# A change to a kernel

A Trainium2 kernel in Tile. Each change is traced through the code before it is run; then its result is given, and at the end why.

## The inputs

From the reference program:

~~~python
D_MODEL = 1024
BATCH = 1
SEQ = 256
DEPTH = 2
HEAD_DIM = 64
ROPE_THETA = 10000.0
GRID_W = 64
Q_BLOCK = 128
EPS = 1e-6
NEG_INF = -1e30
DA_HEADS = 4
GQ_HEADS = 8
GQ_KV = 2
DIL_GROUPS = ((128, 1), (512, 4), (2048, 16))
DIL_HEADS = 8
WIN_BLOCK = 64
NA_HEADS = 8
NA_ROWS = 8
NA_COLS = 16
NA_QC = 16
NA_KC_BLK = NA_QC + NA_COLS
N_BRANCH = 4
BRANCH_W = 512
D_FF = 2816
CONV_W = 3
A_QK = DA_HEADS * 2 * HEAD_DIM
A_V = DA_HEADS * 2 * HEAD_DIM
B_Q = GQ_HEADS * HEAD_DIM
B_KV = GQ_KV * HEAD_DIM
C_QKV = len(DIL_GROUPS) * DIL_HEADS * HEAD_DIM
D_QKV = NA_HEADS * HEAD_DIM
GATE_W = N_BRANCH * D_MODEL
PART_SIZES = (A_QK, A_QK, A_V, B_Q, B_KV, B_KV, C_QKV, C_QKV, C_QKV, D_QKV, D_QKV, D_QKV, GATE_W)
N_IN = sum(PART_SIZES)
kernel_name = 'hybrid_gated_mixer_encoder'
_drawn_inputs = setup_inputs
def setup_inputs(seed: int = 0) -> dict:
    key = jax.random.key(seed)
    ks = jax.random.split(key, 16)
    def nrm(k, shape, scale):
        return jax.random.normal(k, shape, jnp.float32) * scale
    return {
        'x': nrm(ks[0], (BATCH, SEQ, D_MODEL), 1.0),
        'norm1_g': 1.0 + nrm(ks[1], (DEPTH, D_MODEL), 0.02),
        'w_in': nrm(ks[2], (DEPTH, D_MODEL, N_IN), D_MODEL ** -0.5),
        'qk_g': 1.0 + nrm(ks[3], (DEPTH, N_BRANCH, 2, HEAD_DIM), 0.02),
        'lam': nrm(ks[4], (DEPTH, 4, HEAD_DIM), 0.1),
        'subln_g': 1.0 + nrm(ks[5], (DEPTH, 2 * HEAD_DIM), 0.02),
        'rpb': nrm(ks[6], (DEPTH, NA_HEADS, 2 * NA_ROWS - 1, 2 * NA_COLS - 1), 0.1),
        'w_branch': nrm(ks[7], (DEPTH, N_BRANCH, BRANCH_W, D_MODEL), BRANCH_W ** -0.5),
        'w_out': nrm(ks[8], (DEPTH, D_MODEL, D_MODEL), D_MODEL ** -0.5),
        'norm2_g': 1.0 + nrm(ks[9], (DEPTH, D_MODEL), 0.02),
        'w_up': nrm(ks[10], (DEPTH, D_MODEL, 2 * D_FF), D_MODEL ** -0.5),
        'conv_w': nrm(ks[11], (DEPTH, CONV_W, 2 * D_FF), CONV_W ** -0.5),
        'conv_b': nrm(ks[12], (DEPTH, 2 * D_FF), 0.02),
        'w_down': nrm(ks[13], (DEPTH, D_FF, D_MODEL), D_FF ** -0.5),
    }
def setup_inputs(seed=0):
    import zlib
    import numpy as np
    out = dict(_drawn_inputs(seed))
    spreads = {}
    factors = {'qk_g': 3.715, 'subln_g': 4.483, 'rpb': 4.034, 'norm2_g': 2.8, 'conv_b': 2.818}
    for name, (base, spread) in spreads.items():
        noise = np.random.default_rng([zlib.crc32(name.encode()), seed]).standard_normal(out[name].shape)
        drawn = base * np.exp(spread * noise) if base else spread * noise
        out[name] = jnp.asarray(drawn.astype(out[name].dtype))
    for name, factor in factors.items():
        out[name] = (out[name] * factor).astype(out[name].dtype)
    return out
~~~

## The kernel

This version passes the check below. Parts that the changes do not touch are left out, as marked.

~~~python
import math
from contextlib import ExitStack
import numpy as np
import concourse.bass as bass
import concourse.tile as tile
from concourse import mybir
from concourse.masks import make_identity
F32 = mybir.dt.float32
F32R = mybir.dt.float32r
AF = mybir.ActivationFunctionType
ALU = mybir.AluOpType
AX = mybir.AxisListType
DM = 1024
S = 256
DEPTH = 2
HD = 64
DFF = 2816
N_IN = 12544
EPS = 1e-6
BIG = 1e30
AQ, AK, AV, BQ, BKV, CQ, CK, CV, DQ, DK, DV, GATES = (
    0, 512, 1024, 1536, 2048, 2304, 3840, 5376, 6912, 7424, 7936, 8448)
MA, MB, MC, MD = range(4)
LOAD_AHEAD = 3
def constants():
# ... lines 26 to 28 left out
    def angles(pos, dim):
        inv = np.float32(10000.0) ** (-(np.arange(0, dim, 2, dtype=np.float32) / np.float32(dim)))
        return (pos.astype(np.float32)[..., None] * inv.astype(np.float32)).astype(np.float32)
    def half_split(a):
        c, s = np.cos(a), np.sin(a)
        return np.concatenate([c, c], -1), np.concatenate([-s, s], -1)
# ... lines 35 to 39 left out
    rope[:, 1, 1] = np.concatenate([sr, sc], -1)
    p = np.arange(128)
    cb = 2 * np.arange(2)[None] + p[:, None] // 64
    c = 16 * cb + p[:, None] // 4 % 4 * 4 + p[:, None] // 16 % 4
    kc = np.clip(16 * cb - 8, 0, 32)[..., None] + np.arange(32)
    start = np.clip(c - 8, 0, 48)[..., None]
    maskd = np.where((kc >= start) & (kc < start + 16), 0.0, BIG).astype(np.float32)
    maskc = np.zeros((128, 2, 384), np.float32)
    cls = p // 4 % 4
    same = np.where(cls[:, None] == cls[None, :64], 0.0, BIG)
    for a in range(2):
        maskc[:, a, :256] = np.where(np.abs(tile_tok[:, a][:, None] - tok[None]) <= 64, 0.0, BIG)
        maskc[:64, a, 320:] = same[:64]
        maskc[64:, a, 256:320] = same[64:]
    perm = np.zeros((128, 128), np.float32)
    perm[64 * (p // 64) + 16 * (3 - p % 4) + 15 - (4 * (p // 4 % 4) + p // 16 % 4), p] = 1.0
    return np.concatenate([rope.reshape(128, -1), maskd.reshape(128, -1), perm], 1), maskc
def half(a, t):
    return a[..., t * 128:(t + 1) * 128]
def four(p):
    return p.rearrange("p (k n) -> p k n", k=4)
ORDER = "qD kB kD qB kA vD qA vA gD0 kC1 kC0 qC1 bD0 gD1 vC0 qC0 qC2 bD1 kC2 vC1 vC2 gB0 bB0 gB1 bB1 gA0 bA0 gA1 bA1 gC0 bC0 gC1 bC1"
UNITS = {MD: (11, 0.85), MB: (9.75, 1.1), MA: (22.75, 1.1), MC: (37.5, 0.8)}
class Trunk:
    def __init__(self, tc, ctx, d):
        self.tc, self.nc, self.d = tc, tc.nc, d
        pool = lambda name, bufs, **kw: ctx.enter_context(tc.tile_pool(name=name, bufs=bufs, **kw))
        self.cp = pool("consts", 1)
        self.wp = pool("weights", 5)
        self.ap = pool("acts", 1)
        self.tp = pool("temps", 2)
        self.pp = pool("psum", 1, space=bass.MemoryType.PSUM)
        self.n = 0
        self.pairs = set()
        self.hold = {}
        self.late = set()
        self.jobs = []
        self.sched = {}
    def name(self, s):
        self.n += 1
        return f"{s}_{self.n}"
    def sb(self, pool, tag, shape, dt=F32, bufs=None):
        kw = {} if bufs is None else {"bufs": bufs}
        return pool.tile(shape, dt, tag=tag, name=self.name(tag), **kw)
    def t4(self, shape, dt=F32):
        return self.sb(self.ap, "t4", shape, dt, bufs=16)
    def ps(self, tag, shape=(128, 512)):
        bufs = {"mm": 4, "s": 1, "tp": 2, "o": 1}[tag]
        return self.pp.tile(list(shape), F32, tag=tag, name=self.name(tag), bufs=bufs)
    def small(self, tag, cols, bufs=4):
        return self.sb(self.tp, "sm_" + tag, [128, cols], F32, bufs=bufs)
    def setup(self):
        nc, d = self.nc, self.d
        self.x = self.cp.tile([128, 2, DM], F32, tag="x", name="x")
        self.ident = self.cp.tile([128, 128], F32, tag="ident", name="ident")
        make_identity(nc, self.ident)
        self.mhalf = self.cp.tile([128, 8], F32, tag="mhalf", name="mhalf")
        nc.gpsimd.memset(self.mhalf, -0.5)
        self.cst = self.cp.tile([128, 704], F32, tag="cst", name="cst")
        self.maskc = self.cp.tile([128, 2, 384], F32, tag="maskc", name="maskc")
        self.rope = self.cst[:, :512].rearrange("p (m c t d) -> p m c t d", m=2, c=2, t=2)
        self.maskd = self.cst[:, 512:576].rearrange("p (t k) -> p t k", t=2)
        self.perm = self.cst[:, 576:]
        self.hTh = self.cp.tile([128, 8, S], F32R, tag="hTh", name="hTh")
        self.hTl = self.cp.tile([128, 8, S], F32R, tag="hTl", name="hTl")
        self.tab = self.cp.tile([128, 3, 2, 2, 2, 64], F32, tag="tab", name="tab")
        self.dtab = self.cp.tile([128, 64], F32, tag="dtab", name="dtab")
        self.cwT = self.cp.tile([128, 4, 44], F32, tag="cwT", name="cwT")
    def late_setup(self):
        nc, d = self.nc, self.d
        nc.sync.dma_start(self.cst, d["cst"])
        nc.sync.dma_start(self.maskc, d["maskc"])
    def dram(self, name, offset, ap):
        t = self.d[name]
        return bass.AP(t.tensor, offset, ap)
    def rows(self, name, u, c0, n):
        return self.dram(name, u * DM + c0, [[4 * DM, 16], [64 * DM, 4], [1, n]])
    def load_g(self, l, which):
        g = self.t4([128, DM])
        self.nc.sync.dma_start(g, self.dram(which, l * DM, [[0, 128], [1, DM]]))
        return g
    def rsqrt_mean(self, dst, ss, n):
        nc = self.nc
        nc.gpsimd.tensor_scalar(dst, ss, EPS, None, op0=ALU.add)
        nc.gpsimd.tensor_tensor(dst, dst, self.mhalf[:, :n], ALU.pow)
    def prologue(self, l):
        nc = self.nc
        qkg = self.sb(self.tp, "qn", [128, 512], F32, bufs=3).rearrange("p (m k d) -> p m k d", m=4, k=2)
        nc.sync.dma_start(qkg, self.dram("qk_g", l * 512, [[0, 128], [1, 512]]))
        lam = self.sb(self.tp, "t2", [128, 512], F32, bufs=1)[:, :256].rearrange("p (a d) -> p a d", a=4)
        nc.sync.dma_start(lam, self.dram("lam", l * 256, [[0, 128], [1, 256]]))
        self.sg = self.sb(self.cp, "sg", [128, 1], F32, bufs=2)
        nc.sync.dma_start(self.sg, self.dram("subln_g", l * 128, [[1, 128], [1, 1]]))
        self.lambda_init = 0.8 - 0.6 * math.exp(-0.3 * l)
# ... lines 134 to 148 left out
        nc.vector.scalar_tensor_tensor(self.dtab, qkg[:, MD, 0, :], -0.125, qkg[:, MD, 1, :], op0=ALU.mult, op1=ALU.mult)
        pr = self.sb(self.tp, "lamp", [128, 2, 64], F32, bufs=1)
        lv = lam.rearrange("p (a b) d -> p a b d", b=2)
        nc.vector.tensor_tensor(pr, lv[:, :, 0, :], lv[:, :, 1, :], ALU.mult)
        s2 = self.small("lam", 2, 2)
        nc.vector.tensor_reduce(s2, pr, AX.X, ALU.add)
        nc.scalar.activation(s2, s2, AF.Exp)
        self.neglam = self.sb(self.cp, "neglam", [128, 1], F32, bufs=2)
        nc.vector.tensor_tensor(self.neglam, s2[:, 1:2], s2[:, 0:1], ALU.subtract)
        nc.vector.tensor_scalar(self.neglam, self.neglam, -self.lambda_init, None, op0=ALU.add)
        nc.vector.tensor_scalar(self.sg, self.sg, 1.0 - self.lambda_init, None, op0=ALU.mult)
    def bias_loads(self, l):
        self.braw = []
        for t in range(2):
            raw = self.t4([128, 8, 125])
            for s in range(2):
                cb = 2 * t + s
                off = l * 3720 + 124 + min(max(16 * cb - 8, 0), 32) - 16 * cb
                for r in range(4):
                    self.nc.sync.dma_start(raw[64 * s + 16 * r:64 * s + 16 * r + 16],
                                           self.dram("rpb", off + 31 * r, [[1, 16], [465, 8], [1, 125]]))
            self.braw.append(raw)
    def neigh_bias(self, slots=None):
        self.G = self.sb(self.ap, "G", [128, 2048], F32, bufs=1)
        self.dbias = self.G.rearrange("p (t h k) -> p t h k", t=2, h=8)
        for i in range(4):
            t, h = i // 2, 4 * (i % 2)
            p = self.ps(("s", "tp", "tp", "o")[i])
            self.nc.tensor.matmul(p[:, :500], self.perm, self.braw[t][:, h:h + 4, :], start=True, stop=True)
            if slots is None:
                self.bias_out(p, t, h)
            else:
                self.at(slots + i, 2, lambda p=p, t=t, h=h: self.bias_out(p, t, h, (self.last_split,)))
    def bias_out(self, p, t, h, after=None):
        base, mb = p[:], self.maskd[:, t, :]
        mk = bass.AP(mb.tensor, mb.offset, [mb.ap[0], (0, 4), (4, 8), (1, 4)])
        for j in range(4):
            rows = bass.AP(base.tensor, base.offset + 125 * j, [base.ap[0], (31, 4), (4, 8), (1, 4)])
            out = self.dbias[:, t, h + j, :].rearrange("p (u c r) -> p r c u", u=4, c=8)
            with self.behind(after):
                self.nc.vector.tensor_tensor(out, mk, rows, ALU.subtract)
    def conv_params(self, l):
        nc = self.nc
        raw = self.t4([44, 4, 128])
        nc.sync.dma_start(raw[:, 0:3, :], self.dram("conv_w", l * 3 * 2 * DFF, [[128, 44], [2 * DFF, 3], [1, 128]]))
        nc.sync.dma_start(raw[:, 3, :], self.dram("conv_b", l * 2 * DFF, [[128, 44], [1, 128]]))
        self.cwraw = raw
    def conv_transpose(self):
        p = self.ps("tp")
        for j in range(4):
            self.nc.tensor.transpose(p[:, j * 44:(j + 1) * 44], self.cwraw[:, j, :], self.ident[:44, :44])
        self.nc.vector.tensor_copy(self.cwT, p[:, :176].rearrange("p (j c) -> p j c", j=4))
    def add_jobs(self, *jobs):
        self.jobs.extend(jobs)
    def load(self, j):
        if j >= len(self.jobs):
            return
        job = self.jobs[j]
        job["w"] = self.sb(self.wp, "w", [128, 2048], F32, bufs=3)
        for dst, src in job["src"](job["w"][:]):
            self.nc.sync.dma_start(dst, src)
    def split(self, i):
        j, c = divmod(i, 2)
        if j >= len(self.jobs):
            return
        job = self.jobs[j]
        hi = self.sb(self.wp, "hi", [128, 1024], F32R, bufs=5)
        lo = self.sb(self.wp, "lo", [128, 1024], F32R, bufs=5)
        w = job["w"][:, c * 1024:(c + 1) * 1024]
        self.nc.scalar.copy(hi, w)
        self.last_split = self.nc.vector.tensor_tensor(lo, w, hi[:].bitcast(F32), ALU.subtract).ins
        job.setdefault("hl", []).append((hi, lo))
    def at(self, j, q, fn):
        self.sched.setdefault((j, q), []).append(fn)
    def fat(self, s, fn):
        j = math.floor(s)
        self.at(j, int((s - j) * 4), fn)
# ... lines 226 to 254 left out
    def behind(self, last):
        stack = ExitStack()
        for i in last or ():
            stack.enter_context(self.tc.issue_after(i))
        return stack
    def mm3(self, out, xh, xl, wh, wl, first, last, stationary_w=False):
        mm = self.nc.tensor.matmul
        if stationary_w:
            mm(out, wh, xh, start=first, stop=False)
            mm(out, wl, xh, start=False, stop=False)
            mm(out, wh, xl, start=False, stop=last)
        else:
            mm(out, xh, wh, start=first, stop=False)
            mm(out, xh, wl, start=False, stop=False)
            mm(out, xl, wh, start=False, stop=last)
    def tok_block(self, src, xs, kt0, nkt, tot, out, cols, tile_major=False, local=False):
        steps = [(k, t) for k in range(nkt) for t in range(2)]
        if tile_major:
            steps = [(k, t) for t in range(2) for k in range(nkt)]
        per = len(steps) // 4
        nh = nkt // 2
        def mm(hl, q):
            xh, xl = xs()
            o = out()
            hv, lv = ([hl[h][i].rearrange("p (k n) -> p k n", k=nh) for h in range(len(hl))] for i in range(2))
            todo = steps[q * per:(q + 1) * per]
            if tile_major and isinstance(o[1], tuple) and q >= 2:
                todo = [(k, 1) for k in range(nkt)]
            for k, t in todo:
                kt = kt0 + k
                kx = k if local else kt
                h, lo = hv[k // nh], lv[k // nh]
                parts = [(o[t], 0, cols)] if not isinstance(o[t], tuple) else [(o[t][i], i * cols // 2, cols // 2) for i in range(2)]
                if tile_major and len(parts) == 2:
                    parts = [parts[q - 2]]
                for p, c0, cn in parts:
                    self.mm3(p[:, :cn], half(xh[:, kx, :], t), half(xl[:, kx, :], t), h[:, k % nh, c0:c0 + cn], lo[:, k % nh, c0:c0 + cn], kt == 0, kt == tot - 1)
        return {"src": src, "mm": mm}
    def wsrc(self, name, base, ld, row0, nkt, col0, cols):
        def src(w):
            return [(w.rearrange("p (k n) -> p k n", k=nkt),
                     self.dram(name, base + row0 * ld + col0, [[ld, 128], [128 * ld, nkt], [1, cols]]))]
        return src
    def in_block(self, l, col0, tile_major=False):
        cell = {}
        def out():
            if "o" not in cell:
                cell["o"] = [self.ps("mm"), self.ps("mm")]
            return cell["o"]
        xs = lambda: (self.hTh, self.hTl)
        for h in range(2):
            self.add_jobs(self.tok_block(self.wsrc("w_in", l * DM * N_IN, N_IN, h * 512, 4, col0, 512),
                                         xs, h * 4, 4, 8, out, 512, tile_major=tile_major))
        return cell
    def norm_vec(self, t, g, ss, n):
        nc = self.nc
        rs = self.small("nr", 1)
        nc.vector.tensor_scalar(rs, ss[:, 0:1], ss[:, 1:2], EPS, op0=ALU.add, op1=ALU.add)
        if n == 3:
            nc.vector.tensor_tensor(rs, rs, ss[:, 2:3], ALU.add)
        nc.gpsimd.tensor_tensor(rs, rs, self.mhalf[:, :1], ALU.pow)
        xn = self.t4([128, DM])
        for i in range(2):
            s = slice(i * 512, (i + 1) * 512)
            nc.vector.scalar_tensor_tensor(xn[:, s], self.x[:, t, s], rs[:, 0:1], g[i] if isinstance(g, list) else g[:, s], op0=ALU.mult, op1=ALU.mult)
        return xn
    def norm_tr(self, t, xn, by_token=False):
        for i in range(2):
            p = self.ps("mm")
            for k in range(4):
                self.last_tr = self.nc.tensor.transpose(p[:, k * 128:(k + 1) * 128], xn[:, i * 512 + k * 128:i * 512 + (k + 1) * 128], self.ident).ins
            hl = [a[:, i * 4:i * 4 + 4, :] for a in (self.hTh, self.hTl)]
            if not by_token:
                last = self.evac_split([(four(p), *(half(a, t) for a in hl))])
                continue
            pv = p.rearrange("p (k u c r) -> p u k c r", k=4, u=2, c=16)
# ... lines 331 to 333 left out
    def evac_split(self, parts, scale=None):
        nc = self.nc
        for p, h, lo in parts:
            i0 = nc.scalar.copy(h, p) if scale is None else nc.scalar.activation(h, p, AF.Copy, scale=scale)
        for p, h, lo in parts:
            if scale is None:
                i1 = nc.vector.tensor_tensor(lo, p, h.bitcast(F32), ALU.subtract)
            else:
                i1 = nc.vector.scalar_tensor_tensor(lo, p, scale, h.bitcast(F32), op0=ALU.mult, op1=ALU.subtract)
        return i0.ins, i1.ins
    def sumsq(self, t, cols, ss, i, vector=False):
        junk = self.sb(self.tp, "sq", [128, 512], F32, bufs=1)
        if vector:
            xs = self.x[:, t, cols]
            self.nc.vector.tensor_tensor_reduce(junk[:, :cols.stop - cols.start], xs, xs, 1.0 / DM, 0.0, ALU.mult, ALU.add, ss[:, i:i + 1])
            return
        self.nc.scalar.activation(junk[:, :cols.stop - cols.start], self.x[:, t, cols], AF.Square, scale=1.0 / 32.0,
                                  accum_out=ss[:, i:i + 1])
    def qk_vec(self, p, t, m, k, nh, res):
        nc = self.nc
        w = nh * 64
        sq = self.sb(self.tp, "sq", [128, 512], F32, bufs=1)
        nc.scalar.activation(sq[:, :w], p[:, :w], AF.Square, scale=0.125)
        rs = self.small("qr", 8)
        hv = lambda a: a.rearrange("p (h d) -> p h d", d=64)
        nc.vector.tensor_reduce(rs[:, :nh], hv(sq[:, :w]), AX.X, ALU.add)
        self.rsqrt_mean(rs[:, :nh], rs[:, :nh], nh)
        qn = self.sb(self.tp, "qn", [128, 512], F32, bufs=3)
        nc.vector.tensor_tensor(hv(qn[:, :w]), hv(p[:, :w]), rs[:, :nh].unsqueeze(2).to_broadcast([128, nh, 64]), ALU.mult)
        if m == MD:
# ... lines 364 to 366 left out
        else:
            t2 = self.sb(self.tp, "t2", [128, 512], F32, bufs=1)
            hw = 16 if m == MB else 32
            rv = lambda a: a.rearrange("p (h b w) -> p h b w", b=2, w=hw)
            tv = lambda a: a.rearrange("p (a b w) -> p a b w", b=2, w=hw)
            na = 64 // (2 * hw)
            for a in range(na):
                for b in range(2):
                    o = t2[:, :w].rearrange("p (h a b w) -> p h a b w", a=na, b=2, w=hw)[:, :, a, b, :]
                    i = qn[:, :w].rearrange("p (h a b w) -> p h a b w", a=na, b=2, w=hw)[:, :, a, 1 - b, :]
                    sv = tv(self.tab[:, m, k, 1, t, :])[:, a, b, :]
                    nc.vector.tensor_tensor(o, i, sv.unsqueeze(1).to_broadcast([128, nh, hw]), ALU.mult)
            nc.vector.tensor_tensor(hv(qn[:, :w]), hv(qn[:, :w]),
                                    self.tab[:, m, k, 0, t, :].unsqueeze(1).to_broadcast([128, nh, 64]), ALU.mult)
            nc.vector.tensor_tensor(qn[:, :w], qn[:, :w], t2[:, :w], ALU.add)
        res[t] = qn
    def head_transpose(self, qn):
        p = self.ps("tp")
        for i in range(4):
            self.nc.tensor.transpose(p[:, i * 128:(i + 1) * 128], qn[:, i * 128:(i + 1) * 128], self.ident)
        return p
    def qk_transpose(self, res, t, dst, m, k):
        nc = self.nc
        qn = res[t]
        if m == MB and k == 1:
            p = self.ps("tp")
            dup = self.sb(self.tp, "t2", [128, 512], F32, bufs=1)
            src = qn[:, :128].rearrange("p (g d) -> p g d", g=2).unsqueeze(2).to_broadcast([128, 2, 2, 64])
            nc.vector.tensor_copy(dup[:, :256].rearrange("p (g r d) -> p g r d", g=2, r=2), src)
            for i in range(2):
                nc.tensor.transpose(p[:, i * 128:(i + 1) * 128], dup[:, i * 128:(i + 1) * 128], self.ident)
            self.evac_split([(p[:, :256].rearrange("p (k n) -> p k n", k=2), half(dst[:, 0], t), half(dst[:, 1], t))])
            return
        p = self.head_transpose(qn)
        if m == MD and k == 0:
            src = p.rearrange("p (k u c j) -> p u k c j", k=4, u=2, c=4)
            out = dst.rearrange("p k (c u j) -> p u k c j", c=4, u=4)
            for u in range(2):
                nc.scalar.copy(out[:, 2 * t + u], src[:, u])
            return
        nc.scalar.copy(dst[:, :, t * 128:(t + 1) * 128], p.rearrange("p (k n) -> p k n", k=4))
    def unit(self, u):
        return {"S": lambda: self.score(u), "T": lambda: self.transp(u), "V": lambda: self.pv(u)}
    def dense_score(self, out, st, h, t):
        mm = self.nc.tensor.matmul
        q = half(st["qs"][h % 2][:, h // 2], t)
        if "ks" not in st:
            for i in range(2):
                mm(out, q, st["kT"][0][:, i, h // 4, :], start=i == 0, stop=i == 1)
            return
        r = slice(64 * (h % 2), 64 * (h % 2) + 64)
        mm(out, q, st["ks"][h % 2][:, h // 2, :], start=True, stop=False)
        mm(out, q[r], st["ks"][2][r, h // 2, :], start=False, stop=True)
    def score(self, u):
        nc = self.nc
        m, t = u["m"], u["t"]
        st = u["st"]
        p = self.ps("s")
        e = self.sb(self.tp, "e", [128, 512], F32, bufs=3)
        u["e"] = e
        if "sums" not in st:
            st["sums"] = {}
        if t not in st["sums"]:
            st["sums"][t] = self.small("sums", 8)
        sums = st["sums"][t]
        if m == MC:
            h = u["h"]
            pr, r = h // 2, slice(64 * (h % 2), 64 * (h % 2) + 64)
            self.dense_score(p[:, :256], st, h, t)
            for b in range(2):
                bs = slice(t * 128 + 64 * b, t * 128 + 64 * b + 64)
                for g in (1, 2):
                    c0 = 256 + 64 * ((g - 1) if b == 0 else (2 - g))
                    nc.tensor.matmul(p[64 * b:64 * b + 64, c0:c0 + 64], st["qT"][g][r, pr, bs], st["kT"][g][r, pr, bs], start=True, stop=True)
            mn = self.small("mn", 4)
            nc.vector.tensor_tensor_reduce(e[:, :384], p[:, :384], self.maskc[:, t, :], 1.0, 3e38, ALU.add, ALU.min, mn[:, 0:1])
            nc.scalar.activation(e[:, :384], e[:, :384], AF.Exp, scale=-1.0, bias=mn[:, 0:1], accum_out=sums[:, h:h + 1])
            return
        if m == MD:
            mn = self.small("mn", 4)
            heads = [2 * i + u["k"] for i in range(4)]
            r = slice(64 * u["k"], 64 * u["k"] + 64)
            for i, h in enumerate(heads):
                kv = st["kT"][0][r, h // 2, :].rearrange("p (u x) -> p u x", u=4)
                for s in range(2):
                    cb = 2 * t + s
                    c0 = min(max(16 * cb - 8, 0), 32)
                    nc.tensor.matmul(p[64 * s:64 * s + 64, i * 128:(i + 1) * 128], st["qT"][0][r, h // 2, 64 * cb:64 * cb + 64],
                                     kv[:, :, c0:c0 + 32], start=True, stop=True)
            for i, h in enumerate(heads):
                s = slice(i * 128, (i + 1) * 128)
                nc.vector.tensor_tensor_reduce(e[:, s], p[:, s], self.dbias[:, t, h, :], 1.0, 3e38, ALU.add, ALU.min, mn[:, i:i + 1])
                nc.scalar.activation(e[:, s], e[:, s], AF.Exp, scale=-1.0, bias=mn[:, i:i + 1], accum_out=sums[:, h:h + 1])
            return
        k = u["k"]
        h0 = 4 * (k // 2) + k % 2
        heads = (h0, h0 + 2)
        for i, h in enumerate(heads):
            self.dense_score(p[:, i * 256:(i + 1) * 256], st, h, t)
        mn = self.small("mn", 4)
        nc.vector.tensor_reduce(mn[:, :2], p.rearrange("p (c k) -> p c k", c=2), AX.X, ALU.max, negate=True)
        for i, h in enumerate(heads):
            s = slice(i * 256, (i + 1) * 256)
            c = 2 * k + i if m == MB else h
            nc.scalar.activation(e[:, s], p[:, s], AF.Exp, bias=mn[:, i:i + 1], accum_out=sums[:, c:c + 1])
        if m == MA and k % 2 == 1:
# ... lines 473 to 477 left out
            for i in range(2):
                s = slice(i * 256, (i + 1) * 256)
                nc.vector.scalar_tensor_tensor(e[:, s], e[:, s], cf[:, 2 + i:3 + i], e0[:, s], op0=ALU.mult, op1=ALU.add)
        if m == MB:
            r = self.small("cf", 4)
            nc.vector.reciprocal(r[:, :2], sums[:, 2 * k:2 * k + 2])
            for i in range(2):
                s = slice(i * 256, (i + 1) * 256)
                nc.scalar.activation(e[:, s], e[:, s], AF.Copy, scale=r[:, i:i + 1])
        st["prev"] = e
    def transp(self, u):
# ... lines 489 to 492 left out
        p = self.ps("tp")
# ... lines 494 to 496 left out
        if u["m"] == MB:
            u["pt"] = [self.sb(self.tp, "pt", [128, 512], F32R, bufs=4) for i in range(2)]
            self.evac_split([(p, *u["pt"])])
            return
        pt = self.sb(self.tp, "pt", [128, 512], F32, bufs=4)
        nc.vector.tensor_copy(pt[:, :n * 128], p[:, :n * 128])
        u["pt"] = pt
    def pv(self, u):
# ... lines 505 to 507 left out
        m, t, st, pt = u["m"], u["t"], u["st"], u["pt"]
# ... lines 509 to 514 left out
        if m == MC:
            h = u["h"]
            s = slice(h * 64, (h + 1) * 64)
            for i in range(2):
                nc.tensor.matmul(o[:, s], blk(i), v[0][:, i, s], start=i == 0, stop=False)
            for b in range(2):
                nc.tensor.matmul(o[64 * b:64 * b + 64, s], blk(2)[:, 64 * b:64 * b + 64], v[1 + b][:, t, s], start=False, stop=True)
        elif m == MD:
            for i in range(4):
                h = 2 * i + u["k"]
                hs = slice(h * 64, (h + 1) * 64)
                for s in range(2):
                    nc.tensor.matmul(o[64 * s:64 * s + 64, hs], blk(i)[:, 64 * s:64 * s + 64], v[1 + t][:, s, hs], start=True, stop=True)
        elif m == MA:
            for c in range(2):
                h = u["k"] - 1 + c
                s = slice(h * 128, (h + 1) * 128)
                for i in range(2):
                    nc.tensor.matmul(o[:, s], blk(2 * c + i), v[0][:, i, s], start=i == 0, stop=i == 1)
        else:
            g, par = u["k"] // 2, u["k"] % 2
            ph, pl = (a.rearrange("p (i k q) -> p k i q", i=2, k=2) for a in pt)
            for i in range(2):
                vh, vl = (v[:, j, i, g * 64:g * 64 + 64] for j in range(2))
                self.mm3(o[:64, par * 256:(par + 1) * 256], ph[:, i], pl[:, i], vh, vl, i == 0, i == 1, stationary_w=True)
            if par:
                self.o_over_q(st, o, slice(2 * g, 2 * g + 2), t * 128, 128)
                del st["o"][t]
            return
        if u["last"]:
            self.finish(u, o)
    def finish(self, u, o):
        nc = self.nc
        m, t, st = u["m"], u["t"], u["st"]
# ... lines 549 to 552 left out
        if "osb" not in st:
            st["osb"] = self.t4([128, 2, 512])
        osb = st["osb"]
        r = self.small("rcp", 8)
        if m == MA:
            nc.vector.reciprocal(r[:, :4], sums.rearrange("p (h c) -> p h c", c=2)[:, :, 0])
            sq = self.sb(self.tp, "sq", [128, 512], F32, bufs=1)
            nc.vector.tensor_tensor(hv(osb[:, t, :]), hv(o[:]), r[:, :4].unsqueeze(2).to_broadcast([128, 4, 128]), ALU.mult)
            nc.scalar.activation(sq, osb[:, t, :], AF.Square, scale=1.0 / math.sqrt(128.0))
# ... lines 562 to 568 left out
    def o_tiles(self, st):
        if "oT" not in st:
            st["oT"] = [self.t4([128, 4, S], F32R) for i in range(2)]
        return st["oT"]
    def o_over_q(self, st, o, pairs, t0, n):
        st["oT"] = st["qs"]
        oh, ol = (a[:, pairs, t0:t0 + n] for a in st["oT"])
        ov = o.rearrange("p (a i q) -> p a i q", a=2, q=n)
        self.evac_split([(ov[:64, a], oh[64 * a:64 * a + 64], ol[64 * a:64 * a + 64]) for a in range(2)])
    def o_transpose(self, st, m, t):
# ... lines 579 to 581 left out
        p = self.ps("tp")
        for i in range(4):
            nc.tensor.transpose(p[:, i * 128:(i + 1) * 128], st["osb"][:, t, i * 128:(i + 1) * 128], self.ident)
        oh, ol = self.o_tiles(st)
        if m == MD:
            pv = p.rearrange("p (k s u j) -> p s k u j", k=4, s=2, u=4)
            v = lambda a: a.rearrange("p k (u t s j) -> p t s k u j", u=4, t=2, s=2)[:, t]
            self.evac_split([(pv[:, s], v(oh)[:, s], v(ol)[:, s]) for s in range(2)])
        else:
            self.evac_split([(four(p), half(oh, t), half(ol, t))], scale=st["scale"][:, 0:1] if m == MA else None)
    def layer(self, l):
        nc = self.nc
        base = len(self.jobs)
        J = lambda s: base + s
        if not hasattr(self, "neglam_l"):
            self.neglam_l, self.sg_l = {}, {}
        def start():
            if l == 0:
                self.late_setup()
                self.bias_loads(0)
            self.prologue(l)
            if l == 0:
                self.neigh_bias()
            self.neglam_l[l] = self.neglam
            self.sg_l[l] = self.sg
        stt = [{"qT": {}, "kT": {}, "v": []} for _ in range(4)]
        slot = [0]
        def qk(m, k, c, col0, tile_major=False):
            cell = self.in_block(l, col0, tile_major)
            slot[0] += 2
            e = slot[0] - 1
            res = {}
            def vec(t):
                self.qk_vec(cell["o"][t], t, m, k, 8, res)
            def tr(t):
                T = stt[m]["kT" if k else "qT"]
                if t == 0:
                    T[c] = self.t4([128, 4, S])
                self.qk_transpose(res, t, T[c], m, k)
            def tr_q(t):
                if t == 0:
                    stt[m]["qs"] = [self.t4([128, 4, S], F32R) for i in range(2)]
                p = self.head_transpose(res[t])
                self.evac_split([(four(p[64 * i:64 * i + 64]), half(a[64 * i:64 * i + 64], t), half(a[64 - 64 * i:128 - 64 * i], t))
                                 for i, a in enumerate(stt[m]["qs"])])
            def tr_k(t):
                if t == 0:
                    stt[m]["ks"] = [self.t4([128, 4, S], F32R) for i in range(3)]
                p = self.head_transpose(res[t])
                lo = stt[m]["ks"][2]
                for i in range(2):
                    r = slice(64 * i, 64 * i + 64)
                    hi = stt[m]["ks"][i]
                    for j in range(2):
                        nc.scalar.copy(half(hi[64 * j:64 * j + 64], t), four(p[r]))
                    nc.vector.tensor_tensor(half(lo[r], t), four(p[r]), half(hi[r], t).bitcast(F32), ALU.subtract)
            f = tr if m == MD or c else (tr_k if k else tr_q)
            self.at(J(e), 3, lambda: vec(0))
            self.at(J(e), 3, lambda: vec(1))
            self.at(J(e + 2), 0, lambda: f(0))
            self.at(J(e + 2), 2, lambda: f(1))
        def vblock(m, col0, g=0):
            cell = self.in_block(l, col0)
            slot[0] += 2
            e = slot[0] - 1
            def ev():
                v = stt[m]["v"]
                if g == 0:
                    v.append(self.t4([128, 2, 512]))
                elif g == 1:
                    v.extend([self.t4([128, 2, 512]), self.t4([128, 2, 512])])
                for t in range(2):
                    o = cell["o"][t]
                    if g == 0:
                        nc.scalar.copy(v[0][:, t, :], o)
                        continue
                    for b in range(2):
                        r = slice(64 * b, 64 * b + 64)
                        w = r if g == 1 else slice(64 - 64 * b, 128 - 64 * b)
                        nc.scalar.copy(v[1 + b][w, t, :], o[r])
            def windows():
                v = stt[MD]["v"]
                for i in range(2):
                    v.append(self.t4([128, 2, 512]))
                for cb in range(4):
                    c0 = min(max(16 * cb - 8, 0), 32)
                    for u in range(4):
                        nc.sync.dma_start(v[1 + cb // 2][32 * u:32 * u + 32, cb % 2, :],
                                          v[0][64 * (u % 2) + c0:64 * (u % 2) + c0 + 32, u // 2, :])
            self.at(J(e), 3, ev)
            if m == MD:
                self.at(J(e + 1), 1, windows)
        def bkv():
            cell = {}
            def out():
                if "o" not in cell:
                    cell["o"] = [self.ps("mm"), self.ps("mm")]
                return cell["o"]
            self.add_jobs(self.tok_block(self.wsrc("w_in", l * DM * N_IN, N_IN, 0, 8, BKV, 256),
                                         lambda: (self.hTh, self.hTl), 0, 8, 8, out, 256))
            slot[0] += 1
            e = slot[0] - 1
            res = {}
            def vec():
                v = stt[MB]["v"] = self.t4([128, 2, 2, 128], F32R)
                for t in range(2):
                    self.qk_vec(cell["o"][t], t, MB, 1, 2, res)
                    self.evac_split([(cell["o"][t][:, 128:256], v[:, 0, t], v[:, 1, t])])
            def tr(t):
                T = stt[MB]["kT"]
                if t == 0:
                    T[0] = self.t4([128, 2, 2, S], F32R)
                self.qk_transpose(res, t, T[0], MB, 1)
            self.at(J(e), 3, vec)
            self.at(J(e + 2), 0, lambda: tr(0))
            self.at(J(e + 2), 2, lambda: tr(1))
        def gate(i, c):
            cell = self.in_block(l, GATES + i * DM + c * 512)
            slot[0] += 2
            e = slot[0] - 1
            def ev():
                self.gates = self.sb(self.ap, "gates", [128, 2, 512], F32, bufs=1)
                for t in range(2):
                    nc.scalar.activation(self.gates[:, t], cell["o"][t], AF.Tanh, scale=0.5)
            self.at(J(e), 3, ev)
        def branch(i, c, first):
            cell = {}
            def out():
                if "o" not in cell:
                    cell["o"] = [self.ps("mm"), self.ps("mm")]
                return cell["o"]
            xs = lambda: stt[i]["oT"]
            self.add_jobs(self.tok_block(self.wsrc("w_branch", (l * 4 + i) * 512 * DM, DM, 0, 4, c * 512, 512),
                                         xs, 0, 4, 4, out, 512))
            slot[0] += 1
            e = slot[0] - 1
            def ev():
                if first and c == 0:
                    self.G = self.sb(self.ap, "G", [128, 2048], F32, bufs=1)
                for t in range(2):
                    g, mg = self.gates[:, t], self.mslice(c, t)
                    if first:
                        nc.vector.scalar_tensor_tensor(mg, g, 1.0, cell["o"][t], op0=ALU.add, op1=ALU.mult)
                    else:
                        nc.vector.scalar_tensor_tensor(g, g, 1.0, cell["o"][t], op0=ALU.add, op1=ALU.mult)
                        nc.vector.tensor_tensor(mg, mg, g, ALU.add)
            self.at(J(e), 3, ev)
        def units(m, s0, step=1):
            n = {MA: 4, MB: 4, MC: 8, MD: 2}[m]
            i = 0
            for t in range(2):
                for k in range(n):
                    u = {"m": m, "t": t, "st": stt[m], "l": l, "last": k == n - 1, ("h" if m == MC else "k"): k}
                    s = s0 + i * step
                    self.fat(J(s), lambda u=u: self.score(u))
                    self.fat(J(s + 1.25), lambda u=u: self.transp(u))
                    self.fat(J(s + 2), lambda u=u: self.pv(u))
                    i += 1
        def scale_a():
            stt[MA]["scale"] = self.sg_l[l]
        seen = set()
        for what in ORDER.split():
# ... lines 744 to 754 left out
            elif kind == "g":
                gate(i, c)
                if i not in seen:
                    for t in range(2):
                        self.at(J(slot[0] - 1), t, lambda i=i, t=t: self.o_transpose(stt[i], i, t))
            else:
                branch(i, c, seen <= {i})
# ... lines 762 to 771 left out
        def merged_t(i, t):
            if i not in mt:
                mt[i] = (self.t4([128, 4, S], F32R), self.t4([128, 4, S], F32R))
            p = self.ps("tp")
            for k in range(4):
                nc.tensor.transpose(p[:, k * 128:(k + 1) * 128], self.mslice(i, t)[:, k * 128:(k + 1) * 128], self.ident)
            self.evac_split([(four(p), half(mt[i][0][:], t), half(mt[i][1][:], t))], scale=0.5)
        for t in range(2):
            self.at(J(ns - 3), 1 + t, lambda t=t: merged_t(0, t))
            self.at(J(ns), t, lambda t=t: merged_t(1, t))
        acc = {}
        def wout_out(c):
            def out():
                if c not in acc:
                    acc[c] = [self.ps("mm"), self.ps("mm")]
                    if c == 1:
                        acc[c][1] = (acc[c][1], self.ps("o"))
                return acc[c]
            return out
# ... lines 791 to 796 left out
        def resid(t, cols, src, i):
            if t not in sst:
                sst[t] = self.small("ss", 4)
            xs = self.x[:, t, cols]
            nc.vector.tensor_tensor(xs, xs, src, ALU.add)
            self.sumsq(t, cols, sst[t], i, vector=(t, i) == (1, 2))
        def out_c0(t):
            resid(t, slice(0, 512), acc[0][t], 0)
        def pre_norm2():
            self.g2 = self.load_g(l, "norm2_g")
            self.conv_params(l)
# ... lines 808 to 835 left out
        def up(p, z, cells):
            def mm(hl, q):
                for c in range(2):
                    if "o" not in cells[c]:
                        cells[c]["o"] = self.ps("mm")
                hv, lv = (a.rearrange("p (k n) -> p k n", k=4) for a in hl[q // 2])
                for k in (2 * q, 2 * q + 1):
                    for c in range(2):
                        cs = slice(c * 128, (c + 1) * 128)
                        self.mm3(cells[c]["o"][:, z * 256:(z + 1) * 256], self.hTh[:, k, :], self.hTl[:, k, :], hv[:, k % 4, cs], lv[:, k % 4, cs],
                                 k == 0, k == 7, stationary_w=True)
            self.add_jobs({"src": self.wsrc("w_up", l * DM * 2 * DFF, 2 * DFF, 0, 8, z * DFF + p * 256, 256), "mm": mm})
            slot[0] += 1
        def post(c, cell):
            o = cell["o"]
            y = self.sb(self.tp, "e", [128, 512], F32, bufs=3)
            cw = lambda j, z: self.cwT[:, j, z * 22 + c:z * 22 + c + 1]
            for z in range(2):
# ... lines 854 to 857 left out
                nc.vector.scalar_tensor_tensor(y[:, b:b + 255], o[:, b + 1:b + 256], cw(2, z), y[:, b:b + 255],
                                               op0=ALU.mult, op1=ALU.add)
            s = self.sb(self.tp, "pt", [128, 512], F32, bufs=4)
            nc.scalar.activation(s[:, :256], y[:, :256], AF.Silu)
            nc.vector.tensor_tensor(s[:, 256:], s[:, :256], y[:, 256:], ALU.mult)
            if c % 4 == 0:
                gh[c // 4] = (self.t4([128, 4, S], F32R), self.t4([128, 4, S], F32R))
            h, lo = (a[:, c % 4, :].rearrange("p (u c r) -> p r c u", u=4, c=16) for a in gh[c // 4])
            g = s[:, 256:].rearrange("p (r c u) -> p r c u", r=4, c=16)
            nc.scalar.copy(h, g)
            nc.vector.tensor_tensor(lo, g, h.bitcast(F32), ALU.subtract)
        for p in range(11):
            cells = [{}, {}]
# ... lines 871 to 875 left out
        def down(i):
            def mm(hl, q):
                if not dacc:
                    dacc.extend([self.ps("s"), self.ps("tp"), self.ps("tp"), self.ps("o")])
                steps = [(k, t) for k in range(2) for t in range(2)]
                pairs = [(steps[q][0], steps[q][1], c) for c in range(2)]
                if i == 9:
                    pairs = [(q % 2, q // 2, c) for c in range(2)]
                if i == 10:
                    pairs = [(k, q // 2, q % 2) for k in range(2)]
                for k, t, c in pairs:
                    kt = 2 * i + k
                    g, gl = gh[kt // 4]
                    sl = slice(t * 128, (t + 1) * 128)
                    cs = slice(c * 512, (c + 1) * 512)
                    self.mm3(dacc[2 * t + c][:, :], g[:, kt % 4, sl], gl[:, kt % 4, sl], hl[k][0][:, cs], hl[k][1][:, cs], kt == 0, kt == 21)
            self.add_jobs({"src": self.wsrc("w_down", l * DFF * DM, DM, i * 256, 2, 0, 1024), "mm": mm})
            slot[0] += 1
        for i in range(11):
# ... lines 895 to 897 left out
        def fin(t, c):
            cs = slice(c * 512, (c + 1) * 512)
            xs = self.x[:, t, cs]
            nc.vector.tensor_tensor(xs, xs, dacc[2 * t + c], ALU.add)
# ... lines 902 to 915 left out
            def lg():
                self.g1 = self.load_g(l + 1, "norm1_g")
# ... lines 918 to 922 left out
    def mslice(self, c, t):
        o = c * 1024 + t * 512
        return self.G[:, o:o + 512]
    def keep_warm(self, n, w):
        p = self.ps("s")
        for i in range(n):
            last = self.nc.tensor.matmul(p[:, :w], self.ident, self.cst[:, :w], start=True, stop=True).ins
        return (last,)
    def first_norm(self):
        nc, d = self.nc, self.d
        warm = self.small("warm", 1, 1)
        nc.scalar.activation(warm, self.mhalf[:, :1], AF.Exp)
        job = self.jobs[0]
        job["w"] = self.sb(self.wp, "w", [128, 2048], F32, bufs=3)
        (dst, src), = job["src"](job["w"][:])
        for t in range(2):
            for u in (2 * t, 2 * t + 1):
                nc.sync.dma_start(self.x[64 * (u % 2):64 * (u % 2) + 64, t, :], self.rows("x", u, 0, DM))
            nc.sync.dma_start(dst[:, 2 * t:2 * t + 2], bass.AP(src.tensor, src.offset + t * 256 * N_IN, [src.ap[0], (src.ap[1][0], 2), src.ap[2]]))
            if t == 0:
                row = self.t4([1, DM])
                nc.scalar.dma_start(row, self.dram("norm1_g", 0, [[DM, 1], [1, DM]]))
        ones = self.small("ones", 128, 1)[:1]
        nc.gpsimd.memset(ones, 1.0)
        g = [self.ps("mm") for i in range(2)]
        for i in range(2):
            nc.tensor.matmul(g[i], ones, row[:, i * 512:(i + 1) * 512], start=True, stop=True)
        for t in range(2):
            ss = self.small("ss", 4)
            for i in range(2):
                self.sumsq(t, slice(i * 512, (i + 1) * 512), ss, i)
            xn = self.norm_vec(t, g, ss, 2)
            if t == 0:
                self.norm_tr(0, xn)
            else:
                self.at(0, 0, lambda: self.norm_tr(1, xn))
def trunk_kernel(tc, d):
    with ExitStack() as ctx:
        k = Trunk(tc, ctx, d)
        for l in range(DEPTH):
            k.layer(l)
        k.setup()
        k.first_norm()
        k.run()
_INS = ["x", "norm1_g", "w_in", "qk_g", "lam", "subln_g", "rpb", "w_branch", "w_out", "norm2_g", "w_up", "conv_w", "conv_b", "w_down"]
def build(shapes):
    import concourse.bacc as _bacc
    nc = _bacc.Bacc("TRN2", target_bir_lowering=False, num_devices=1)
    d = {n: nc.dram_tensor(f"in_{n}_dram", s, mybir.dt.float32, kind="ExternalInput").ap() for n, s in shapes.items()}
    d["out"] = nc.dram_tensor("out_0_dram", (1, S, DM), mybir.dt.float32, kind="ExternalOutput").ap()
    with tile.TileContext(nc, schedule_with_timeline_sim=True) as tc:
        trunk_kernel(tc, d)
    return nc
def kernel(**inputs):
    from concourse.bass_utils import run_bass_kernel_spmd as _run
    arrays = {n: np.ascontiguousarray(inputs[n]) for n in _INS}
    arrays["cst"], arrays["maskc"] = constants()
    nc = build({n: a.shape for n, a in arrays.items()})
    r = _run(nc, [{f"in_{n}_dram": a for n, a in arrays.items()}], core_ids=[0])
    return r.results[0]["out_0_dram"]
~~~

## The check

Each version is built for the chip and then run in the instruction-level simulator with its race detector on. The run must end, and the outputs must be finite and agree with the reference within bounds. A version can fail by a data race, a semaphore race, a deadlock, NaN or inf, wrong values, a read of memory that it has not written, or a refusal by the build. The simulator fills memory that was never written with NaN and refuses most reads of bytes that still belong to an earlier tile. Tile gives a tile its slot at its first write; tiles of one tag take their slots in the order in which the code first writes them, while other ready work may be reordered; a deadlock over slots is found when the kernel is built.

## Change 1, to the kernel above

~~~diff
--- before.py
+++ after.py
@@ -82,7 +82,7 @@
         kw = {} if bufs is None else {"bufs": bufs}
         return pool.tile(shape, dt, tag=tag, name=self.name(tag), **kw)
     def t4(self, shape, dt=F32):
-        return self.sb(self.ap, "t4", shape, dt, bufs=16)
+        return self.sb(self.ap, "t4", shape, dt, bufs=18)
     def ps(self, tag, shape=(128, 512)):
         bufs = {"mm": 4, "s": 1, "tp": 2, "o": 1}[tag]
         return self.pp.tile(list(shape), F32, tag=tag, name=self.name(tag), bufs=bufs)
@@ -414,9 +414,8 @@
             for i in range(2):
                 mm(out, q, st["kT"][0][:, i, h // 4, :], start=i == 0, stop=i == 1)
             return
-        r = slice(64 * (h % 2), 64 * (h % 2) + 64)
-        mm(out, q, st["ks"][h % 2][:, h // 2, :], start=True, stop=False)
-        mm(out, q[r], st["ks"][2][r, h // 2, :], start=False, stop=True)
+        for i in range(2):
+            mm(out, q, st["ks"][2 * i + h % 2][:, h // 2, :], start=i == 0, stop=i == 1)
     def score(self, u):
         nc = self.nc
         m, t = u["m"], u["t"]
@@ -626,15 +625,15 @@
                                  for i, a in enumerate(stt[m]["qs"])])
             def tr_k(t):
                 if t == 0:
-                    stt[m]["ks"] = [self.t4([128, 4, S], F32R) for i in range(3)]
+                    stt[m]["ks"] = [self.t4([128, 4, S], F32R) for i in range(4)]
                 p = self.head_transpose(res[t])
-                lo = stt[m]["ks"][2]
                 for i in range(2):
                     r = slice(64 * i, 64 * i + 64)
-                    hi = stt[m]["ks"][i]
+                    hi, lo = stt[m]["ks"][i], stt[m]["ks"][2 + i]
                     for j in range(2):
                         nc.scalar.copy(half(hi[64 * j:64 * j + 64], t), four(p[r]))
-                    nc.vector.tensor_tensor(half(lo[r], t), four(p[r]), half(hi[r], t).bitcast(F32), ALU.subtract)
+                    for j in range(2):
+                        nc.vector.tensor_tensor(half(lo[64 * j:64 * j + 64], t), four(p[r]), half(hi[r], t).bitcast(F32), ALU.subtract)
             f = tr if m == MD or c else (tr_k if k else tr_q)
             self.at(J(e), 3, lambda: vec(0))
             self.at(J(e), 3, lambda: vec(1))
@@ -967,7 +966,7 @@
 _INS = ["x", "norm1_g", "w_in", "qk_g", "lam", "subln_g", "rpb", "w_branch", "w_out", "norm2_g", "w_up", "conv_w", "conv_b", "w_down"]
 def build(shapes):
     import concourse.bacc as _bacc
-    nc = _bacc.Bacc("TRN2", target_bir_lowering=False, num_devices=1)
+    nc = _bacc.Bacc("TRN2", target_bir_lowering=False, num_devices=1, dynamic_dma_scratch_size=2048)
     d = {n: nc.dram_tensor(f"in_{n}_dram", s, mybir.dt.float32, kind="ExternalInput").ap() for n, s in shapes.items()}
     d["out"] = nc.dram_tensor("out_0_dram", (1, S, DM), mybir.dt.float32, kind="ExternalOutput").ap()
     with tile.TileContext(nc, schedule_with_timeline_sim=True) as tc:
~~~

### Trace

1. The diff, hunk by hunk.
 - `t4`: tag "t4" in pool "acts" goes from 16 to 18 slots.
 - `dense_score`: the second matmul's 64-row operands `q[r]` and `ks[2][r]` become full 128-row operands. The list index is now `2 * i + h % 2`, and the PSUM target is unchanged.
 - `tr_k`: `ks` grows from 3 to 4 tiles of tag "t4". The low part is now written to both 64-partition halves of `ks[2 + i]`, with two vector subtracts per i instead of one.
 - `build`: `dynamic_dma_scratch_size=2048` is passed to the builder.

2. Space. The largest "t4" tiles, among them `[128, DM]`, `[128, 4, S]` and `[128, 2, 512]`, take 4096 bytes per partition. Two more slots add 8192 bytes.
 Printed tiles after the change:
 - consts: 8192 + 512 + 32 + 2816 + 3072 + 8192 + 8192 + 6144 + 256 + 704, plus about 128 for `sg` and `neglam`, gives 38240.
 - weights: 3·8192 + 5·4096 + 5·4096 = 65536.
 - acts: 18·4096 + 8192 + 4096 = 86016.
 - temps: qn 6144, t2 2048, sq 2048, e 6144, pt 8192, lamp 512, and the small tags about 1500, gives about 26600.
 The sum is about 216400 bytes. The Trainium skill's SBUF page gives 224 KiB active less a 16 KiB descriptor scratch, which is 212992. With the old scratch, the new total would not fit.

3. Does the fourth hunk cover this? With a 2048-byte scratch the room is 229376 − 2048 = 227328. Left-out lines could hold other tags, so a bound that does not need them is better. The old kernel was built, so it occupied at most 212992 bytes. Adding 8192 gives at most 221184, and at least 6144 bytes remain. The bound takes the argument as bytes per partition, as the name and the 16 KiB default suggest.

4. Who needs the scratch? The carveout holds the descriptor rings of DMAs issued from GpSimd. Every printed `dma_start` is on `nc.sync` or `nc.scalar`, and the printed gpsimd calls are `memset`, `tensor_scalar` and `tensor_tensor`. The Trainium skill's DMA page says HWDGE has no descriptor ring in SBUF. No printed DMA touches the smaller ring. The stores in `fin` are left out.

5. Slots of "t4". Can the fourth tile of `ks` starve the tag? `f = tr if m == MD or c else (tr_k if k else tr_q)` selects `tr_k` only for a k block with c == 0 that goes through `qk`. In `ORDER` these are `kA` and `kC0`; `kB` comes as `bkv`, which uses `kT`, and `kD` uses `tr`. So one layer creates two extra tiles, `ks[3]` of A and `ks[3]` of C.
 Each is read by the same `dense_score` calls as its sibling `ks[1]`, so it is released about when that is. At most two extra tiles are live at once within a layer, against two added slots. In layer 1, the layer 0 pair has had its last reader long before, since the FFN lies between. Any point in program order that fitted 16 slots fits 18.

6. First writes inside `tr_k(0)`. The order is `ks[0]` (scalar copies), `ks[2]` (vector), `ks[1]`, `ks[3]`. Python creates the four at once, but slots are taken at first write. No instruction of this group waits on something later in the group: the subtract for i = 0 reads `hi = ks[0]`, already written. No cycle arises here.

7. Contents of the low tiles. For i = 0, r = 0:64. `hi = ks[0]` gets the even heads' high part on 0:64 and 64:128. The low loop writes `ks[2][0:64]` and `ks[2][64:128]`, both as `p[0:64] - hi[0:64]`. For i = 1, r = 64:128: `ks[1]` holds the odd heads twice, and `ks[3][0:64]` and `ks[3][64:128]` get `p[64:128] - ks[1][64:128]`. With t = 0 and t = 1 the free halves 0:128 and 128:256 of every pair are filled. All 128×4×256 elements of `ks[2]` and `ks[3]` are written before a full read, so there is no NaN fill to meet.

8. Are the subtract's operands legal where output and inputs start in different halves? For i = 0, j = 1 the inputs start at partition 0 and the output at 64. The inputs are one PSUM view and one SBUF view. The Trainium skill's VectorE hang condition needs two SBUF tensor inputs in different quadrants; here there is one, and the PSUM limit of one tensor input also holds. Each engine operand carries its own start partition, and shapes `[64, 4, 128]` agree. `evac_split` in `tr_q` already issues this shape of shifted write, with output `a[64 - 64 * i:...]` from `p[64 * i:...]`. The high part is bitcast to F32, and the output stays F32R.

9. The product. `tr_q` puts in `qs[0]` the high part on 0:64 and the low part on 64:128 for even heads; `qs[1]` has high on 64:128 and low on 0:64. For h = 0: `ks[0]` gives (qh + ql)·kh and `ks[2]` gives (qh + ql)·kl. For h = 5: h % 2 = 1, pair 2, `ks[1]` then `ks[3]`, both of odd heads. For h = 7: pair 3, the last index. The old second matmul gave qh·kl only, so the new sum merely adds ql·kl, a tiny and correct term.

10. Flags and shapes. `start=i == 0, stop=i == 1` gives one clearing matmul, then one that accumulates on the same 128×256 output. In A, the second head's start at columns 256:512 clears bits of columns 0:256, but that group is finished. In C, the F32 matmuls to columns 256:384 come after the dense group closes. Contraction is 128 on both operands, and both are F32R.

11. Ordering. The two extra vector instructions read `p` (tag "tp") and `hi`, and write `lo`. They follow the scalar copies that read the same PSUM bank, and tile dependencies order both. `transp` and `o_transpose` take the next "tp" slot only after the last subtract is released. Shared accesses all go through tiles, with no hand-made semaphore. `run` is left out, so its issue edges are not judged.

12. Other readers of `ks`. `dense_score` is the only printed one; B stays on the `"ks" not in st` path. Lines left out in `layer` may name the list, which cannot be told here.

13. Weighing. No fault was found. The riskiest new access is the full-height read of `ks[2 + h % 2]`, closed by `for j in range(2)` around the subtract into `lo[64 * j:64 * j + 64]`. Remaining risk lies in how the builder takes the scratch argument and in unseen schedule edges. The forecast is that the version passes.

Verdict before the run: it passes the check (chance of passing: 91 in 100).

### Result

The version passed the check.

## Why change 1 passed

A near version deadlocked:

~~~text
DeadlockException: Deadlock detected!
Tile t4_403_2007 (needed by I-2013, InstTensorCopy from kernel.py::407) is waiting for a slot of tag 't4' of pool 'acts' (bufs=16); all of that tag's slots are held by t4_135_725, t4_136_726, t4_164_856, t4_165_857, t4_166_858, t4_167_859, t4_251_1286, t4_252_1287, t4_266_1361, t4_288_1468, t4_289_1469, t4_343_1741, t4_366_1850, t4_367_1851, t4_368_1852, t4_369_1853.
Tile tp_414_2064 (needed by I-2065, InstMatmult from kernel.py::495) is waiting for a slot of tag 'tp' of pool 'psum' (bufs=2); all of that tag's slots are held by tp_404_2008, tp_407_2030.
[cut]
~~~

From that version to this one:

~~~diff
--- before.py
+++ after.py
@@ -83,5 +83,5 @@
         return pool.tile(shape, dt, tag=tag, name=self.name(tag), **kw)
     def t4(self, shape, dt=F32):
-        return self.sb(self.ap, "t4", shape, dt, bufs=16)
+        return self.sb(self.ap, "t4", shape, dt, bufs=18)
     def ps(self, tag, shape=(128, 512)):
         bufs = {"mm": 4, "s": 1, "tp": 2, "o": 1}[tag]
@@ -967,5 +967,5 @@
 def build(shapes):
     import concourse.bacc as _bacc
-    nc = _bacc.Bacc("TRN2", target_bir_lowering=False, num_devices=1)
+    nc = _bacc.Bacc("TRN2", target_bir_lowering=False, num_devices=1, dynamic_dma_scratch_size=2048)
     d = {n: nc.dram_tensor(f"in_{n}_dram", s, mybir.dt.float32, kind="ExternalInput").ap() for n, s in shapes.items()}
     d["out"] = nc.dram_tensor("out_0_dram", (1, S, DM), mybir.dt.float32, kind="ExternalOutput").ap()
~~~

The easiest place to break is the "t4" slot count. `tr_k` now creates four tiles per k block where it created three, and in the printed code it serves `kA` and `kC0`, so one layer holds up to two more tiles.

The near version differs only in `bufs=16` and the missing scratch argument, and it deadlocked. Its message lists 16 holders, among them the runs t4_164 to t4_167 and t4_366 to t4_369. These are likely the `ks` lists of A and C, four tiles each, live together. t4_403 then finds no slot, and both "tp" slots are held as well, likely as a consequence. `bufs=18` adds exactly the two slots that the two fourth tiles take. The rule comes from the message and from Tile's slot rule: a tile needs a free slot of its tag at first write.

The slots cost 2·4096 = 8192 bytes per partition. The printed tiles come to about 216400 bytes, above the about 212,800 left by a 16 KiB scratch, so `dynamic_dma_scratch_size=2048` makes the room. That 18 slots with the old scratch would be refused is not run.

The values hold because both halves of `ks[2 + i]` are written before the 128-row read, and the added product is the small low-by-low term.

On a chip. No chip run of this version is shown, and a pass in the simulator leaves that open.

The trace in hindsight. The forecast was right. Step 5 decided it: two extra tiles against two added slots. The near version's message supports this, since its two likely `ks` groups of four are held at the same time. Steps 2 and 3 recount correctly, with 227328 − 221184 = 6144 bytes left.

Step 11 is false where it says `transp` and `o_transpose` "take the next "tp" slot only after the last subtract is released". Tag "tp" has 2 slots, so the next tile can take the other one.

Step 5's dispatch of `kB` to `bkv`, and the release times, rested partly on left-out lines. The pass settles the doubt over the scratch argument for the build and the simulator. It also settles whether the unseen schedule edges deadlock.

To carry over. When a change adds long-lived tiles to a shared tag, count how many of them are live together and compare that with the slots added, then check that the larger pool still fits beside the DMA scratch.
